# A change to a kernel

A Trainium2 kernel in raw Bass. Each change is traced through the code before it is run; then its result is given, and at the end why.

## The inputs

From the reference program:

~~~python
D_MODEL = 1024
BATCH = 1
SEQ = 256
DEPTH = 1
HEAD_DIM = 64
DSA_HEADS = 16
DSA_KV_DIM = 64
IDX_HEADS = 8
IDX_DIM = 32
DSA_TOPK = 256
NSA_HEADS = 16
NSA_KV_HEADS = 2
NSA_GROUP = NSA_HEADS // NSA_KV_HEADS
CMP_BLOCK = 32
CMP_STRIDE = 16
SEL_BLOCK = 64
SEL_TOPN = 4
WINDOW = 512
SSD_INNER = 2 * D_MODEL
SSD_HEAD_DIM = 64
SSD_HEADS = SSD_INNER // SSD_HEAD_DIM
SSD_GROUPS = 4
SSD_HPG = SSD_HEADS // SSD_GROUPS
SSD_STATE = 128
SSD_CONV_DIM = SSD_INNER + 2 * SSD_GROUPS * SSD_STATE
CONV_WIDTH = 4
SSD_CHUNK = 128
D_FF = 4 * D_MODEL
Q_BLOCK = 128
EPS = 1e-6
NEG = -1e30
IN_SPLITS = (DSA_HEADS * HEAD_DIM, DSA_KV_DIM, DSA_KV_DIM, IDX_HEADS * IDX_DIM, IDX_DIM, IDX_HEADS,
             NSA_HEADS * HEAD_DIM, 6 * NSA_KV_HEADS * HEAD_DIM, 3 * NSA_HEADS,
             SSD_INNER, SSD_CONV_DIM, SSD_HEADS, 3 * D_MODEL)
D_IN = sum(IN_SPLITS)
DEPTH_2 = 2
EPS_RMS = 1e-6
EPS_LN = 1e-5
W_CONV = D_MODEL
CONV_K = 31
W_POOL = D_MODEL
POOL_WINDOWS = (2, 4, 8, 16)
def setup_inputs(seed=0):
    out = dict(first_inputs(seed))
    for name, value in second_inputs(seed + 1).items():
        if name != "x":
            out[name + "_2"] = value
    return out
def setup_inputs(seed=0):
    import zlib
    import numpy as np
    out = dict(_drawn_inputs(seed))
    spreads = {}
    factors = {'dsa_q_norm': 8.0,
     'dsa_k_norm': 8.0,
     'nsa_q_norm': 8.0,
     'nsa_k_norm': 8.0,
     'nsa_cmp_pos': 8.0,
     'ssd_conv_b': 3.809,
     'ssd_d': 6.833,
     'ssd_norm_g': 5.202,
     'norm2_g': 3.207,
     'norm_even_2': 7.798,
     'conv_a_b_2': 61.642,
     'ln_a_g_2': 64.0,
     'ln_a_b_2': 64.0,
     'pool_b_2': 31.372,
     'pool_scale_2': 2.826,
     'norm_odd_2': 39.04,
     'conv_c_b_2': 36.08,
     'b_rg_2': 195.674,
     'b_ig_2': 64.0,
     'final_norm_2': 23.088}
    for name, (base, spread) in spreads.items():
        noise = np.random.default_rng([zlib.crc32(name.encode()), seed]).standard_normal(out[name].shape)
        drawn = base * np.exp(spread * noise) if base else spread * noise
        out[name] = jnp.asarray(drawn.astype(out[name].dtype))
    for name, factor in factors.items():
        out[name] = (out[name] * factor).astype(out[name].dtype)
    return out
~~~

## The kernel

This version passes the check below. Parts that the changes do not touch are left out, as marked.

~~~python
from contextlib import ExitStack
import concourse.bass as bass
from concourse import mybir
F32 = mybir.dt.float32
F32R = mybir.dt.float32r
ALU = mybir.AluOpType
ACT = mybir.ActivationFunctionType
AX = mybir.AxisListType
P = 128
S = 256
NT = S // P
D = 1024
# ... lines 13 to 15 left out
MARK = -3e38
TOPK = 64
SCALE = HD ** -0.5
N_CMP = 15
# ... lines 20 to 24 left out
RING = 5
HIS = 3
AHEAD = 2
TOK = 408
# ... lines 29 to 39 left out
PHASES = [("iq", 2, 8), ("ik", 1, 8), ("dk", 1, 8), ("kc", 1, 8), ("vc", 1, 8), ("ks", 1, 8), ("kw", 1, 8),
          ("dq", 8, 8), ("nq", 8, 8), ("xbc", 24, 8), ("sz", 16, 8), ("mg", 24, 8),
# ... lines 42 to 58 stand in the diff
WCMP = 80
RL, IDX = 96, 100
IQ, IKZ = 112, 114
XW, HST = 112, 116
# ... lines 63 to 69 stand in the diff
    jobs = {name: [("job", name, i) for i in range(n)] for name, n, _ in PHASES}
    def squared(q, projections, tag=None):
        for c, job in enumerate(projections):
# ... lines 73 to 88 left out
    for n, job in enumerate(HEAD):
# ... lines 90 to 106 left out
    for n, job in enumerate(jobs["dq"] + jobs["nq"]):
# ... lines 108 to 149 left out
    at = 0
    for n, job in enumerate(wide):
# ... lines 152 to 182 left out
    pool, a_gate, even_yb = jobs["pool"], jobs["a_gate"], jobs["even_yb"]
    val_glu, b_val = jobs["val_glu"], jobs["b_val"]
    first = val_glu[0:6]
# ... lines 186 to 188 left out
    LATE_EVEN, done = val_glu[0:6], -1
    conv, columns = 0, 0
    for job in first + jobs["b_gate"] + pool[0:4] + a_gate[0:4] + pool[4:8] + a_gate[4:8]:
# ... lines 192 to 214 left out
    for c in range(8):
        out += ([even_yb[5 + c // 2]] if c in (0, 2, 4) else []) + [("lnout", c)]
        if c >= 3:
# ... lines 218 to 256 stand in the diff
    order = [s for s in out if s[0] == "job"]
# ... lines 258 to 270 left out
def psum_tenants(steps):
    turns = {"proj": [], "score": [], "turn": [], "pv": [], "mean": []}
    where = {}
    def add(group, key, readers):
        where[key] = (group, len(turns[group]))
        turns[group].append(readers)
# ... lines 277 to 287 stand in the diff
        elif k == "uA":
            add("score", s, "A")
        elif k in ("vcmp", "pT", "sB", "btr"):
# ... lines 291 to 297 left out
        elif k in ("norm", "acum", "ynorm"):
            add("mean", s, "A")
        elif k == "qsq":
            add("pv", s, "A")
        elif k == "ln":
            add("mean", s, "A")
# ... lines 304 to 310 stand in the diff
    blocks, first = {}, {}
    at = 0
# ... lines 313 to 315 left out
        first[s], blocks[s] = at, n
# ... lines 317 to 319 left out
    milestone, used, filled_at = 0, {}, {}
# ... lines 321 to 326 left out
        filled_at[s] = milestone
    with ExitStack() as ctx:
        def sb(name, shape):
            return ctx.enter_context(nc.sbuf_tensor(name, shape, F32))
# ... lines 331 to 333 left out
        def sem(name):
            if name not in sems:
                sems[name] = ctx.enter_context(nc.semaphore(name))
            return sems[name]
# ... lines 338 to 351 left out
        root = sb("root", [P, 2, S])
        rinv = sb("rinv", [P, S])
# ... lines 354 to 369 left out
        ones = sb("ones", [P, P])
# ... lines 371 to 377 left out
        gates = sb("gates", [P, NT, 48])
        sp = sb("sp", [P, 6, 76])
        dta = sb("dta", [P, 64])
# ... lines 381 to 387 stand in the diff
        wtmp = kk_w[:, :, :, :].rearrange("p a b s -> p a (b s)")[:, :, 0:272]
        bank = {"proj": [psum(f"p_proj{i}", [P, 512]) for i in range(3)],
                "score": [psum(f"p_score{i}", [P, 512]) for i in range(2)],
                "turn": [psum("p_turn", [P, 512])]}
# ... lines 392 to 397 stand in the diff
        read = {(g, e): sem(f"{g}_read_{'act' if e == 'A' else 'dve'}") for g in turns for e in "AD"}
        w_in = [sem(f"w_in{i}") for i in range(RING)]
        def A(c, n=1):
            return arena[:, c, :] if n == 1 else arena[:, c:c + n, :]
        def R(c):
            return arena_r[c // 4][:, c % 4, :]
        def flat(c, n):
            return arena[:, c:c + n, :].rearrange("p c s -> p (c s)")
        wtok = flat(WTOK, 13)[:, 0:8 * TOK].rearrange("p (k n) -> p k n", k=8)
        wcmp = flat(WCMP, 8).rearrange("p (v m e) -> p v m e", v=2, m=16)
        kcp = flat(KCP, 4)[:, 0:2 * 32 * N_CMP].rearrange("p (v m g n) -> p v m g n", v=2, m=16, g=2)
        ikz = arena[:, IKZ:IKZ + 4, :]
# ... lines 410 to 415 stand in the diff
        def gate_of(j):
            if j < 16:
                return A((MGA if j < 8 else MGB) + j % 8)
# ... lines 419 to 425 stand in the diff
            return bank[g][n % slots[g]][:, 0:256 if g == "mean" else 512]
        def turn(key):
            return where[key][1]
        def readers_done(eng, key):
            g, n = where[key]
            prev = n - slots[g]
            if prev >= 0:
                for e in turns[g][prev]:
                    eng.wait_ge(read[g, e], sum(e in r for r in turns[g][:prev + 1]))
        def was_read(eng, key, reader="A"):
            g, n = where[key]
            eng.wait_ge(read[g, reader], sum(reader in r for r in turns[g][:n + 1]))
# ... lines 438 to 496 left out
        def _(sp_eng):
            sp_eng.dma_start(par[:, :], cols).then_inc(sem("par_in"), 16)
            for c in range(0, 8, 2):
                sp_eng.dma_start(arena[:, XT + c:XT + c + 2, :], x_t[:, c:c + 2, :]).then_inc(sem(f"x_in{c}"), 16)
            for u in range(n_units):
                if u == RING:
                    sp_eng.dma_start(wtok, w_tok).then_inc(sem("wtok_in"), 16)
# ... lines 504 to 509 stand in the diff
                sp_eng.wait_ge(sem("hf_ready"), 8 * HF_ROUND[4] + c + 2)
                sp_eng.dma_start(out[:, c:c + 2, :], arena[:, HF + c:HF + c + 2, :]).then_inc(sem("stored"), 16)
            sp_eng.wait_ge(sem("stored"), 64)
        @block.gpsimd
        def _(pool):
            consts = sem("consts")
            counts, last = {}, []
            def note(semaphore):
                n = str(semaphore.name)
                counts[n] = counts.get(n, 0) + 1
                last[:] = [semaphore, counts[n]]
            def settle():
                if last:
                    pool.wait_ge(*last)
                    last.clear()
            def link(ins):
                ins.then_inc(sem("pool_chain"), 1)
                note(sem("pool_chain"))
                settle()
# ... lines 529 to 549 left out
            for s in steps:
# ... lines 551 to 601 left out
                elif k == "winsum":
# ... lines 603 to 608 left out
                    while reach < w:
                        dst = wtmp[:, flip, :]
# ... lines 611 to 619 left out
        def _(act):
            act.dma_start(row[:, :], rows).then_inc(sem("row_in"), 16)
            counts, last = {}, []
            def note(semaphore):
                n = str(semaphore.name)
                counts[n] = counts.get(n, 0) + 1
                last[:] = [semaphore, counts[n]]
            def settle():
                if last:
                    act.wait_ge(*last)
                    last.clear()
            def link(ins):
                ins.then_inc(sem("act_chain"), 1)
                note(sem("act_chain"))
                settle()
            def take(key):
                act.wait_ge(filled[where[key][0]], turn(key) + 1)
                return slot(key)
            act.preload_act_table(ACT.Sqrt)
# ... lines 639 to 647 stand in the diff
                    ps = take(s)
                    act.activation(root[:, 0, :], ps, ACT.Sqrt, bias=small[:, 0:1]).then_inc(read["mean", "A"], 1); note(read["mean", "A"])
                elif k == "tok":
                    ps = take(s)
                    act.activation(tok[:, s[1], :], ps[:, 0:TOK], ACT.Copy).then_inc(read["score", "A"], 1); note(read["score", "A"])
                elif k == "softplus":
                    act.wait_ge(read["score", "A"], 2)
# ... lines 655 to 657 left out
                    act.activation(ea[:, :], row[:, 32:64], ACT.Exp).then_inc(sem("ea_ready"), 1); note(sem("ea_ready"))
# ... lines 659 to 795 left out
                elif k == "ln":
                    ps = take(s)
                    act.activation(root[:, 1, :], ps, ACT.Copy).then_inc(read["mean", "A"], 1); note(read["mean", "A"])
                elif k == "lnv":
                    ps = take(s)
                    act.activation(root[:, 0, :], ps, ACT.Sqrt, bias=small[:, 1:2]).then_inc(read["mean", "A"], 1); note(read["mean", "A"])
                elif k == "lnout":
                    c = s[1]
                    act.wait_ge(sem("ln_z"), c + 1)
                    link(act.activation(A(AC + c), A(AC + c), ACT.Identity, bias=half[:, 8 + c:9 + c],
                                        scale=half[:, c:c + 1]))
# ... lines 807 to 813 stand in the diff
                    was_read(act, ("uB", 8 + c // 2), "D")
                    if c == 0:
                        act.wait_ge(read["proj", "D"], gate_reads[15])
                    if c >= 3:
                        act.wait_ge(sem("ysum_done"), c - 2)
                    act.activation(th[:, c % 3, :], A(XB + c), ACT.Square).then_inc(sem("ysq_ready"), 1); note(sem("ysq_ready"))
                elif k == "ffsq":
                    j = s[1]
                    was_read(act, ("job", "ff1", j), "D")
# ... lines 823 to 828 stand in the diff
                        act.wait_ge(sem("scaled"), LATE.index(s) + 1)
                    else:
                        act.wait_ge(filled["proj"], filled_at[s])
                    ps = slot(s)[:, 0:S]
                    done = read["proj", "A"]
                    if name == "pool":
                        act.activation(A(HF + j), ps, ACT.Identity, bias=half[:, 56 + j:57 + j],
                                       scale=col("pool_s", j)).then_inc(done, 1); note(done)
                    elif name == "iq":
                        act.activation(A(IQ + j), ps, ACT.Copy).then_inc(done, 1); note(done)
                    elif name == "ik":
# ... lines 840 to 842 left out
                        ins.then_inc(done, 1); note(done)
                    elif name in ("dk", "kc", "vc", "ks", "kw"):
                        to = {"dk": DK, "kc": KC, "vc": VC, "ks": KS, "kw": KW}[name]
                        act.activation(A(to), ps, ACT.Copy).then_inc(done, 1); note(done)
                    elif name in ("dq", "nq"):
                        n = j if name == "dq" else 8 + j
                        act.activation(A((DQ if name == "dq" else NQ) + j), ps, ACT.Copy)
# ... lines 850 to 859 stand in the diff
                        act.activation(gate_of(j), ps, ACT.Tanh, scale=0.5).then_inc(done, 1); note(done)
                    elif name == "val_glu":
                        c = j // 2
                        if j % 2 == 0:
                            act.activation(A(VA + c), ps, ACT.Copy, scale=0.5).then_inc(done, 1); note(done)
                        else:
                            act.activation(A(TA + c), ps, ACT.Tanh, scale=0.5).then_inc(done, 1); note(done)
                    elif name == "b_val":
# ... lines 868 to 870 left out
                        act.activation(bv[:, j, 16:16 + S], ps, ACT.Copy, scale=1.0 / WINDOWS[j // 2]).then_inc(done, 1); note(done)
                    elif name in ("sz", "a_gate", "b_gate", "gate"):
                        b = ths[0]
                        ths[0] += 1
# ... lines 875 to 893 stand in the diff
            def note(semaphore):
                n = str(semaphore.name)
                counts[n] = counts.get(n, 0) + 1
                last[:] = [semaphore, counts[n]]
            def settle():
                if last:
                    dve.wait_ge(*last)
                    last.clear()
            def link(ins):
                ins.then_inc(sem("dve_chain"), 1)
                note(sem("dve_chain"))
                settle()
            def pair(ins):
                ins.then_inc(sem("dve_chain"), 1)
                note(sem("dve_chain"))
                dve.wait_ge(sem("dve_chain"), counts[str(sem("dve_chain").name)] - 1)
            def take(key):
                dve.wait_ge(filled[where[key][0]], turn(key) + 1)
                return slot(key)
# ... lines 913 to 935 left out
            for s in steps:
# ... lines 937 to 945 left out
                elif k == "halves":
# ... lines 947 to 951 left out
                    link(dve.tensor_scalar(par[:, AT["ssd_cb"]:AT["ssd_cb"] + 24],
                                           par[:, AT["ssd_cb"]:AT["ssd_cb"] + 24], 0.5, None, ALU.mult))
                    link(dve.tensor_tensor(half[:, 56:64], par[:, AT["pool_b"]:AT["pool_b"] + 8],
                                           par[:, AT["pool_s"]:AT["pool_s"] + 8], ALU.mult))
                    link(dve.tensor_tensor(half[:, 52:53], col("dk_g"), col("dq_g"), ALU.mult))
                    link(dve.tensor_scalar(half[:, 53:56], par[:, AT["nk_g"]:AT["nk_g"] + 3], col("nq_g"), None,
# ... lines 958 to 971 stand in the diff
                    src, hi, lo, _, _ = parts[tag]
# ... lines 973 to 978 left out
                elif k == "scale":
                    job = s[1]
                    dve.wait_ge(filled["proj"], filled_at[job])
                    ps = slot(job)[:, 0:S]
                    dve.tensor_tensor(ps, ps, rinv[:, :], ALU.mult).then_inc(sem("scaled"), 1); note(sem("scaled"))
                elif k == "ffr":
                    j = s[1]
                    job = ("job", "ff1", j)
                    dve.wait_ge(filled["proj"], filled_at[job])
                    if j >= 4:
                        dve.wait_ge(sem("ffs_ready"), j - 3)
                    dve.scalar_tensor_tensor(out=A(FFR + j % 4), in0=slot(job)[:, 0:S], scalar=0.0, in1=rinv[:, :],
                                             op0=ALU.max, op1=ALU.mult)\
                        .then_inc(read["proj", "D"], 1); note(read["proj", "D"])
# ... lines 993 to 999 stand in the diff
                    part_remainder(dve, s[1], s[2]).then_inc(sem(f"lo_{s[1]}"), 1)
# ... lines 1001 to 1005 left out
                elif k == "softplus":
# ... lines 1007 to 1029 left out
                    link(dve.scalar_tensor_tensor(out=acc, in0=acc, scalar=1.0, in1=y, op0=ALU.add, op1=ALU.mult))
                    link(dve.tensor_scalar(y, sp[:, 0, :], 0.0, None, ALU.max))
# ... lines 1032 to 1037 stand in the diff
                                                 scalar=-1.0, in1=ea[:, :], op0=ALU.mult, op1=ALU.mult)\
# ... lines 1039 to 1043 left out
                elif k == "cmp_in":
# ... lines 1045 to 1047 left out
                    at = AT["cmp_pos"] + 32 * v + 16 * a
# ... lines 1049 to 1061 left out
                elif k == "qap":
# ... lines 1063 to 1067 left out
                    for half_in in range(2):
                        a = 64 * half_in
                        for half_out in ((half_in,) if i == 0 else (0, 1)):
                            b = 64 * half_out
                            dst = kk[b:b + 64, half_out, :] if i == 0 else kk[b:b + 64, half_in, half_out, :]
# ... lines 1073 to 1147 left out
                elif k == "sA":
                    i = s[1]
                    t, c, kk, q, mask, v, gate = soft(i)
# ... lines 1151 to 1155 left out
                    for h in range(2):
                        n = 32 * t + (0 if gate is None else 16) + 2 * c + h
                        ins = dve.tensor_tensor_reduce(out=x[:, h, :], in0=ps[:, h, :], in1=mask[:, t, 0:kl],
                                                       scale=nrq[:, n:n + 1], scalar=-MARK, op0=ALU.add, op1=ALU.min,
                                                       accum_out=srow[:, i % 4, 2 + h:3 + h])
                    ins.then_inc(read["score", "D"], 1); note(read["score", "D"])
                elif k == "sR":
                    i = s[1]
                    t, c, _, _, _, _, gate = soft(i)
                    dve.wait_ge(sem("e_ready"), i + 1)
                    ins = dve.reciprocal(srow[:, i % 4, 6:8], srow[:, i % 4, 4:6])
                    if gate is not None:
                        link(ins)
                        gt = gates[:, t, :].rearrange("p (h j) -> p h j", j=3)[:, 2 * c:2 * c + 2, gate]
                        ins = dve.tensor_tensor(srow[:, i % 4, 6:8], srow[:, i % 4, 6:8], gt, ALU.mult)
                    ins.then_inc(sem("scale_ready"), 1); note(sem("scale_ready"))
# ... lines 1172 to 1180 stand in the diff
                        ins = dve.scalar_tensor_tensor(out=dst[:, back:S], in0=ps[:, 0:S - back], scalar=w,
                                                       in1=dst[:, back:S], op0=ALU.mult, op1=ALU.add)
                        if tap < 2:
                            link(ins)
                    ins.then_inc(read["proj", "D"], 1); note(read["proj", "D"])
# ... lines 1186 to 1204 left out
                elif k == "uB":
# ... lines 1206 to 1217 left out
                    for cc in range(2):
                        c = 2 * hq + cc
                        ins = dve.tensor_tensor(A(XB + c)[:, P * t:P * t + P], ps[:, P * cc:P * cc + P],
                                                A(SZ + c)[:, P * t:P * t + P], ALU.mult)
# ... lines 1222 to 1228 stand in the diff
                    if s[1] == 0:
# ... lines 1230 to 1254 left out
                elif k == "ln":
                    was_read(dve, s)
                    for c in range(8):
                        ins = dve.tensor_tensor(A(AC + c), A(AC + c), root[:, 1, :], ALU.subtract)
                    link(ins)
                    for c in range(8):
# ... lines 1261 to 1269 stand in the diff
                    link(dve.scalar_tensor_tensor(out=A(SQ + c), in0=A(SQ + c), scalar=1.0, in1=A(AC + c),
                                                  op0=ALU.add, op1=ALU.mult))
# ... lines 1272 to 1301 stand in the diff
                    was_read(dve, s)
                    if s[1] == "sz" and s[2] == 0:
                        dve.wait_ge(sem("kk_ready"), 4)
                    dve.scalar_tensor_tensor(out=A(to), in0=th[:, b % 3, :], scalar=1.0, in1=slot(s)[:, 0:S],
                                             op0=ALU.add, op1=ALU.mult).then_inc(read["proj", "D"], 1)
                    note(read["proj", "D"])
                elif k == "job" and s[1] == "pool":
                    j = s[2]
                    was_read(dve, s)
# ... lines 1311 to 1317 stand in the diff
                    done = read["proj", "D"]
                    mine = sum("D" in r for r in turns["proj"][:turn(s) + 1])
                    if name == "br_dsa":
                        dve.wait_ge(sem("mg_ready"), j + 1)
                        dve.tensor_tensor(A(MGA + j), ps, A(MGA + j), ALU.mult).then_inc(done, 1); note(done)
                    elif name in ("br_nsa", "br_ssd"):
                        dve.wait_ge(sem("mg_ready"), (9 if name == "br_nsa" else 17) + j)
                        dve.tensor_tensor(sqb[:, 0, :], ps, gate_of((8 if name == "br_nsa" else 16) + j), ALU.mult).then_inc(done, 1); note(done)
                        dve.wait_ge(done, mine)
# ... lines 1327 to 1335 left out
        def _(pe):
            pe.wait_ge(sem("zeros"), SMALL_ZEROS)
            seen = set()
            for s in steps:
# ... lines 1340 to 1343 left out
                elif k == "nsum":
# ... lines 1345 to 1349 left out
                    mm = pe.matmul(slot(key), mean_d[:, :], A((HF0 if q == 0 else HF) + c),
# ... lines 1351 to 1353 left out
                elif k == "tok":
# ... lines 1355 to 1358 left out
                    for c in range(8):
                        pe.wait_ge(sem("hf_ready"), c + 1)
                        mm = pe.matmul(slot(s)[:, 0:TOK], A(HF0 + c)[:, P * t:P * t + P], wtok[:, c, :],
# ... lines 1362 to 1499 left out
                elif k == "uA":
# ... lines 1501 to 1503 left out
                    for h in range(4):
                        n = 32 * t + 4 * hq + h
                        mm = pe.matmul(slot(s)[:, P * h:P * h + P], dta[:, n:n + 1].to_broadcast([P, P]),
                                       upper[:, :], start=True, stop=True)
                    mm.then_inc(filled["score"], 1)
                elif k == "uB":
# ... lines 1510 to 1516 left out
                    for h in range(4):
                        head = 4 * hq + h
                        o = slot(s)[64 * (h % 2):64 * (h % 2) + 64, P * (h // 2):P * (h // 2) + P]
                        mm = pe.matmul(o, xd[t][:, 64 * head:64 * head + 64], sbuf_s[:, i % 4, P * h:P * h + P],
                                       start=True, stop=(t == 0), skip_group_check=True)
                        if t == 1:
                            mm = pe.matmul(o, hst[:, 64 * head:64 * head + 64], sbuf_t[:, i % 2, P * h:P * h + P],
                                           start=False, stop=True, skip_group_check=True)
                    mm.then_inc(sem("pv_done"), 1)
                elif k == "ysum":
# ... lines 1527 to 1531 left out
                    pe.matmul(slot(key), mean_d[:, :], th[:, c % 3, :], start=(c == 0), stop=(c == 15),
                              skip_group_check=True).then_inc(filled["mean"] if c == 15 else sem("ysum_done"), 1)
                elif k in ("ln", "lnv"):
# ... lines 1535 to 1537 left out
                    for c in range(8):
                        if k == "lnv":
                            pe.wait_ge(sem("lsq_ready"), c + 1)
# ... lines 1541 to 1552 stand in the diff
                    fresh = tag not in seen
                    if name not in PLAIN:
                        seen.add(tag)
                    if name == "b_val":
                        pe.wait_ge(sem("hf_ready"), 8 * HF_ROUND[2] + 8)
                        rhs = [A(HF + c) for c in range(8)]
# ... lines 1559 to 1568 stand in the diff
                        b = b0 + c
                        u = b // 8
                        if name in PLAIN:
                            if b % 8 == 0:
                                pe.wait_ge(w_in[u % RING], 16 * (u // RING + 1))
                            mm = pe.matmul(slot(s)[:, 0:S], ring[:, u % RING, b % 8, :], rhs[c],
                                           start=(c == 0), stop=(c == n - 1))
                        else:
# ... lines 1577 to 1584 left out
                            mm = pe.matmul(slot(s)[:, 0:S], w_lo, hi, start=False, stop=(c == n - 1))
                        if b % 8 == 7 or c == n - 1:
                            mm.then_inc(filled["proj"], 1)
def kernel(**inputs):
# ... lines 1589 to 1594 left out
    (dq, dk, dv, iq, ik, iw, nq, nkv, ng, sz, xbc, dt, mg) = [w[:, cuts[i]:cuts[i + 1]] for i in range(13)]
    kc, vc, ks, vs, kw, vw = [nkv[:, 128 * i:128 * i + 128] for i in range(6)]
# ... lines 1597 to 1600 left out
    val, glu, a_gate, b_val, b_gate = [even[:, 1024 * i:1024 * i + 1024] for i in range(5)]
    odd = a["w_in_odd_2"][0]
    weights = {
        "iq": tiles(iq), "ik": tiles(np.concatenate([ik] * 4, axis=1)), "dk": tiles(np.concatenate([dk, dk], axis=1)),
        "kc": tiles(kc), "vc": tiles(vc), "ks": tiles(ks), "kw": tiles(kw), "dq": tiles(dq), "nq": tiles(nq),
        "xbc": tiles(xbc), "sz": tiles(sz), "mg": tiles(mg),
        "br_dsa": tiles(a["w_br_dsa"][0]), "br_nsa": tiles(a["w_br_nsa"][0]), "br_ssd": tiles(a["w_br_ssd"][0]),
        "w_out": tiles(a["w_out"][0]), "ff1": tiles(a["w_ff1"][0]), "ff2": tiles(a["w_ff2"][0]),
        "val_glu": np.stack([tiles(val), tiles(glu)], axis=1).reshape(16, 8, 128, 128),
# ... lines 1610 to 1616 stand in the diff
    for s in schedule():
        if s[0] == "job":
            parts.append(weights[s[1]][s[2]])
    stream = np.concatenate(parts, axis=0)
# ... lines 1621 to 1626 stand in the diff
        return np.concatenate([v, v]).reshape(128, 1)
    pos = a["nsa_cmp_pos"][0].reshape(64, 64).T
# ... lines 1629 to 1642 left out
    }
# ... lines 1644 to 1650 stand in the diff
    out = nc.dram_tensor("out_t", (128, 8, 256), F32, kind="ExternalOutput").ap()
    program(nc, *aps, out)
# ... lines 1653 to 1655 left out
~~~

## The check

Each version is built for the chip and then run in the instruction-level simulator with its race detector on. The run must end, and the outputs must be finite and agree with the reference within bounds. A version can fail by a data race, a semaphore race, a deadlock, NaN or inf, wrong values, a read of memory that it has not written, or a refusal by the build. The simulator fills memory that was never written with NaN and refuses most reads of bytes that still belong to an earlier tile.

## Change 1, to the kernel above

~~~diff
--- before.py
+++ after.py
@@ -42,17 +42,17 @@
           ("br_dsa", 8, 8), ("br_nsa", 8, 8), ("br_ssd", 8, 16), ("w_out", 8, 8),
           ("ff1", 32, 8), ("ff2", 8, 32), ("val_glu", 16, 8), ("b_val", 8, 8), ("b_gate", 8, 8),
           ("a_gate", 8, 8), ("pool", 8, 2), ("even_yb", 8, 8), ("even_ya", 8, 8), ("xr", 12, 8), ("gate", 12, 8),
-          ("rg_ig", 24, 1), ("odd_out", 8, 12)]
-ON_VECTOR = {"br_dsa", "br_nsa", "br_ssd", "w_out", "ff1", "ff2", "even_yb", "even_ya", "odd_out"}
-TWICE = {"xbc", "xr", "sz", "a_gate", "b_gate", "gate"}
-LATE_TAG = {"iq": "h0u", "ik": "h0u", "dk": "h0u", "kc": "h0u", "vc": "h0u", "ks": "h0u", "kw": "h0u", "val_glu": "h2u", "xr": "h3u"}
+          ("odd_out", 8, 12)]
+ON_VECTOR = {"br_dsa", "br_nsa", "br_ssd", "w_out", "ff1", "ff2", "even_yb", "even_ya", "xr", "odd_out"}
+TWICE = {"xbc", "sz", "a_gate", "b_gate", "gate"}
+LATE_TAG = {"iq": "h0u", "ik": "h0u", "dk": "h0u", "kc": "h0u", "vc": "h0u", "ks": "h0u", "kw": "h0u", "val_glu": "h2u"}
 HEAD = [("job", "iq", 0), ("job", "iq", 1), ("job", "ik", 0), ("job", "dk", 0), ("job", "kc", 0), ("job", "vc", 0),
         ("job", "ks", 0), ("job", "kw", 0)]
-LATE = HEAD + [("job", "val_glu", j) for j in range(6)] + [("job", "xr", j) for j in range(12)]
+LATE = HEAD + [("job", "val_glu", j) for j in range(6)]
 GAIN = {"h0u": "norm1", "y": "ssd_g", "h1": "norm2", "h2u": "even_g", "h3u": "odd_g"}
 ADDED_BY = {"h1": "w_out", "h2u": "ff2", "h3u": "even_ya"}
 HF_ROUND = {0: 0, 2: 1, 3: 2, 4: 3}
-PLAIN = {"b_val", "pool", "rg_ig"}
+PLAIN = {"b_val", "pool"}
 XT, HH, HL, DQ, NQ, SZ, XB, MGA, MGB, XD = 0, 8, 16, 24, 32, 40, 56, 80, 88, 96
 KCP, DK, KC, VC, KS, KW = 40, 44, 45, 46, 47, 48
 WTOK, HF0 = 56, 69
@@ -63,7 +63,7 @@
 HF = 116
 FFH, FFL, FFR, FFS = 24, 56, 88, 92
 UB, VA, TA, AC, GA, GB, BV, DP, YA, YB, YAL, YBL, SQ = 24, 33, 41, 49, 57, 65, 73, 82, 90, 98, 106, 33, 114
-XC, U2, H3L, GG, LA, W1, H3H, LYH, LYL = 24, 36, 84, 60, 72, 96, 108, 36, 72
+XC, U2, WG, H3L, GG, LA, W1, H3H, LYH, LYL = 24, 36, 48, 84, 60, 72, 96, 108, 36, 72
 ARENA = 124
 def schedule():
     out = []
@@ -218,39 +218,41 @@
             out.append(("split", "ya", c - 3))
     out += [("split", "ya", c) for c in range(5, 8)]
     squared(3, jobs["even_ya"], "h3u")
-    xr, rg_ig = jobs["xr"], jobs["rg_ig"]
     for j in range(12):
-        out.append(xr[j])
+        out.append(jobs["xr"][j])
         if j == 0:
             out += [("nsum", 3, 7), ("norm", 3)]
-        elif j not in (6, 10):
-            out.append(("scale", xr[j - 1]))
-        if j in (5, 9, 11):
-            out.append(("scale", xr[j]))
+        else:
+            out.append(("oconv", j - 1))
         if 2 <= j < 10:
             out += [("hf", 3, j - 2), ("split", "h3", j - 2)]
-        if j >= 1 and j not in (6, 10):
-            out.append(("oconv", j - 1))
-        if j in (5, 9):
-            out.append(("oconv", j))
-            for h in range(j - 5, j - 1):
-                out += [rg_ig[2 * h], rg_ig[2 * h + 1], ("lw", h)]
-        if j >= 6:
-            out.append(("lru", j - 6))
-    out.append(("oconv", 11))
-    for h in range(8, 12):
-        out += [rg_ig[2 * h], rg_ig[2 * h + 1], ("lw", h)]
+        if j == 11:
+            out += [("uroot", h) for h in range(9)]
+        if j >= 2:
+            out.append(("rgi", j - 2))
+        if j >= 3:
+            out.append(("lw", j - 3))
+    gate = jobs["gate"]
     for j in range(12):
-        out.append(jobs["gate"][j])
+        out.append(gate[j])
         if j == 0:
-            out += [("uroot", h) for h in range(12)]
-        if j >= 1:
-            out.append(("scan", j - 1))
-        if j >= 2:
-            out.append(("scanout", j - 2))
-        if j < 6:
-            out.append(("lru", 6 + j))
-    out += [("scan", 11), ("scanout", 10), ("scanout", 11)] + [("split", "ly", c) for c in range(12)]
+            out += [("oconv", 11), ("lw", 9), ("gact", gate[0]), ("rgi", 10)]
+        elif j == 1:
+            out += [("lw", 10), ("gact", gate[1])]
+        else:
+            if j == 2:
+                out += [("rgi", 11)]
+            out += [("scan", j - 2), ("gact", gate[j])]
+            if j == 2:
+                out += [("lw", 11)]
+            if j == 5:
+                out += [("uroot", h) for h in range(9, 12)]
+            if j >= 3:
+                out.append(("scanout", j - 3))
+            if j >= 4:
+                out.append(("split", "ly", j - 4))
+    out += [("scan", 10), ("scanout", 9), ("split", "ly", 8), ("scan", 11), ("scanout", 10), ("split", "ly", 9),
+            ("scanout", 11), ("split", "ly", 10), ("split", "ly", 11)]
     squared(4, jobs["odd_out"])
     out += [("nsum", 4, 7), ("norm", 4)] + [("hf", 4, c) for c in range(8)] + [("store",)]
     at, splits = 0, {}
@@ -277,11 +279,13 @@
     for s in steps:
         k = s[0]
         if k == "job":
-            add("proj", s, "D" if s[1] in ON_VECTOR else "AD" if s[1] in TWICE or s[1] == "rg_ig" and s[2] % 2 else "A")
+            add("proj", s, "D" if s[1] in ON_VECTOR else "AD" if s[1] in TWICE else "A")
         elif k in ("tok", "cmp_mm", "idx", "st"):
             add("score", s, "A")
         elif k in ("sA", "pA", "cbt"):
             add("score", s, "D")
+        elif k == "rgi":
+            add("score", s, "AD")
         elif k == "qm":
             if s[1] == 0:
                 add("mean", ("qroot",), "A")
@@ -304,7 +308,7 @@
         elif k == "lnv":
             add("mean", s, "A")
     return where, turns
-def program(nc, x_t, w_stream, w_tok, w_cmp, cols, rows, out):
+def program(nc, x_t, w_stream, w_tok, w_cmp, w_rgi, cols, rows, out):
     steps = schedule()
     where, turns = psum_tenants(steps)
     slots = {"proj": 3, "score": 2, "turn": 1, "pv": 1, "mean": 1}
@@ -381,7 +385,7 @@
         ea = sb("ea", [P, 32])
         ac = sb("ac", [P, 96])
         dec = sb("dec", [P, 32])
-        half = sb("half", [P, 160])
+        half = sb("half", [P, 172])
         m8 = sb("m8", [P, 8])
         srow = sb("srow", [P, 4, 8])
         crow = row[:, 0:48].rearrange("p (r h) -> p r h", r=3)
@@ -392,6 +396,7 @@
         bank["pv"] = [psum("p_pv", [P, 512])]
         bank["mean"] = [psum("p_mean", [P, 512])]
         xth = bank["mean"][0][:, 0:S]
+        rin = bank["mean"][0][:, S:2 * S]
         filled = {g: sem(f"{g}_filled") for g in turns}
         gate_reads = [sum("D" in r for r in turns["proj"][:where[s][1] + 1]) for s in steps
                       if s[0] == "job" and s[1] in ("sz", "a_gate", "b_gate", "gate")]
@@ -410,6 +415,7 @@
         xd = [flat(XD + 8 * t, 8) for t in range(NT)]
         xw, hst = flat(XW, 4), flat(HST, 8)
         ub = flat(UB, 9)[:, 0:8 * (S + 30)].rearrange("p (c s) -> p c s", c=8)
+        wrgi = flat(WG, 12).rearrange("p (h m n) -> p h m n", h=12, m=2)
         bv = flat(BV, 9)[:, 0:8 * (S + 16)].rearrange("p (c s) -> p c s", c=8)
         def col(name, i=0):
             return par[:, AT[name] + i:AT[name] + i + 1]
@@ -419,7 +425,7 @@
             return [kk_w[:, 0, 0, :], kk_w[:, 0, 1, :], kk_w[:, 1, 0, :], kk_w[:, 1, 1, :],
                     caus[:, 0, :], caus[:, 1, :], sqb[:, 1, :], root[:, 1, :]][j - 16]
         def lru_sum(h):
-            at = (bank["score"] + bank["turn"] + bank["pv"])[h // 2 % 4]
+            at = (bank["turn"] + bank["pv"] + bank["score"])[h // 2 % 4]
             return at[:, S * (h % 2):S * (h % 2) + S]
         def slot(key):
             g, n = where[key]
@@ -504,6 +510,9 @@
                     sp_eng.dma_start(wcmp, w_cmp).then_inc(sem("wcmp_in"), 16)
                 if u >= RING:
                     sp_eng.wait_ge(filled["proj"], used[u - RING])
+                if u == first["job", "even_ya", 5] // 8:
+                    sp_eng.wait_ge(sem("yaf_ready"), 8)
+                    sp_eng.dma_start(flat(WG, 12), w_rgi).then_inc(sem("wrgi_in"), 16)
                 sp_eng.dma_start(ring[:, u % RING, :, :].rearrange("p k n -> p (k n)"),
                                  w_stream[u]).then_inc(w_in[u % RING], 16)
             for c in range(0, 8, 2):
@@ -639,9 +648,9 @@
             act.wait_ge(sem("zeros"), SMALL_ZEROS)
             ths = [0]
             for s in steps:
-                if s in LATE:
+                if s in LATE or s[0] == "job" and s[1] == "gate":
                     continue
-                if s[0] == "scale":
+                if s[0] in ("scale", "gact"):
                     s = s[1]
                 k = s[0]
                 if k == "norm":
@@ -807,7 +816,7 @@
                     act.activation(A(SQ + c), A(AC + c), ACT.Tanh).then_inc(sem("ln_tanh"), 1); note(sem("ln_tanh"))
                 elif k == "uroot":
                     h = s[1]
-                    act.wait_ge(sem("la_ready"), h + 1)
+                    act.wait_ge(sem("u_ready"), h + 1)
                     act.activation(A(U2 + h), A(U2 + h), ACT.Sqrt).then_inc(sem("usqrt"), 1); note(sem("usqrt"))
                 elif k == "ysq":
                     c = s[1]
@@ -823,6 +832,18 @@
                     if j >= 4:
                         act.wait_ge(sem("lo_ff"), j - 3)
                     act.activation(A(FFS + j % 4), A(FFR + j % 4), ACT.Square).then_inc(sem("ffs_ready"), 1); note(sem("ffs_ready"))
+                elif k == "rgi":
+                    h = s[1]
+                    ps = take(s)
+                    rg, ig = ps[:, 0:S], ps[:, S:2 * S]
+                    act.activation(rg, rg, ACT.Tanh, bias=half[:, 16 + h:17 + h], scale=0.5)
+                    act.activation(ig, ig, ACT.Tanh, bias=half[:, 28 + h:29 + h], scale=0.5)\
+                        .then_inc(sem("rgi_tanh"), 1); note(sem("rgi_tanh"))
+                    settle()
+                    act.activation(A(U2 + h), rg, ACT.Tanh, bias=half[:, 40 + h:41 + h],
+                                   scale=half[:, 40 + h:41 + h]).then_inc(sem("u_ready"), 1); note(sem("u_ready"))
+                    act.activation(A(LA + h), rg, ACT.Exp, bias=half[:, 160 + h:161 + h],
+                                   scale=half[:, 160 + h:161 + h]).then_inc(read["score", "A"], 1); note(read["score", "A"])
                 elif k == "job" and s[1] not in ON_VECTOR:
                     _, name, j = s
                     if s in LATE:
@@ -850,10 +871,9 @@
                         if n >= 2:
                             act.wait_ge(sem("qm_done"), n - 1)
                         act.activation(sqb[:, n % 2, :], ps, ACT.Square).then_inc(done, 1); note(done)
-                    elif name in ("xbc", "xr"):
-                        w = half[:, 64 + 4 * j + 3:65 + 4 * j + 3] if name == "xbc" else col("odd_cw", 4 * j + 3)
-                        act.activation(A((XB if name == "xbc" else XC) + j), ps, ACT.Identity, scale=w,
-                                       bias=col("ssd_cb" if name == "xbc" else "odd_cb", j)).then_inc(done, 1); note(done)
+                    elif name == "xbc":
+                        act.activation(A(XB + j), ps, ACT.Identity, scale=half[:, 64 + 4 * j + 3:65 + 4 * j + 3],
+                                       bias=col("ssd_cb", j)).then_inc(done, 1); note(done)
                     elif name == "mg":
                         if j >= 16:
                             was_read(act, ("sA", 47), "D")
@@ -875,19 +895,6 @@
                         if b >= 3:
                             act.wait_ge(read["proj", "D"], gate_reads[b - 3])
                         act.activation(th[:, b % 3, :], ps, ACT.Tanh, scale=0.5).then_inc(done, 1); note(done)
-                    elif name == "rg_ig":
-                        h = j // 2
-                        if j % 2 == 0:
-                            act.activation(A(U2 + h), ps, ACT.Tanh, bias=half[:, 16 + h:17 + h], scale=0.5)\
-                                .then_inc(done, 1); note(done)
-                            settle()
-                            link(act.activation(A(U2 + h), A(U2 + h), ACT.Tanh, bias=half[:, 40 + h:41 + h],
-                                                scale=half[:, 40 + h:41 + h]))
-                            act.activation(A(LA + h), A(U2 + h), ACT.Identity, bias=ones[:, 0:1])\
-                                .then_inc(sem("la_ready"), 1); note(sem("la_ready"))
-                        else:
-                            act.activation(ps, ps, ACT.Tanh, bias=half[:, 28 + h:29 + h], scale=0.5)\
-                                .then_inc(done, 1); note(done)
         @block.vector
         def _(dve):
             counts, last = {}, []
@@ -958,14 +965,16 @@
                                            ALU.mult))
                 elif k == "norm":
                     was_read(dve, s)
-                    link(dve.reciprocal(rinv[:, :], root[:, 0, :]))
+                    link(dve.reciprocal(rin if s[1] == 4 else rinv[:, :], root[:, 0, :]))
                 elif k == "hf":
                     _, q, c = s
+                    if c == 0 and q < 4:
+                        link(dve.tensor_scalar(rin, rinv[:, :], 1.0, None, ALU.mult))
                     if q == 0:
                         dve.wait_ge(sem("par_in"), 16)
                     g = {0: "norm1", 2: "even_g", 3: "odd_g", 4: "final_g"}[q]
                     dve.scalar_tensor_tensor(out=A((HF0 if q == 0 else HF) + c), in0=A(XT + c), scalar=col(g, c),
-                                             in1=rinv[:, :], op0=ALU.mult, op1=ALU.mult)\
+                                             in1=rin, op0=ALU.mult, op1=ALU.mult)\
                         .then_inc(sem("hf_ready"), 1); note(sem("hf_ready"))
                 elif k == "lo":
                     _, tag, c = s
@@ -993,7 +1002,7 @@
                 elif k == "mgr":
                     j = s[1]
                     dve.wait_ge(sem("mg_ready"), 17 + j)
-                    link(dve.tensor_tensor(gate_of(16 + j), gate_of(16 + j), rinv[:, :], ALU.mult))
+                    link(dve.tensor_tensor(gate_of(16 + j), gate_of(16 + j), rin, ALU.mult))
                 elif k == "wsplit" and not on_gpsimd(s[1]):
                     remainder(dve, s[1]).then_inc(sem("w_lo_dve"), 1); note(sem("w_lo_dve"))
                 elif k == "split" and parts[s[1]][4] == "D":
@@ -1032,6 +1041,7 @@
                     link(dve.scalar_tensor_tensor(out=sp[:, 5, :], in0=acc, scalar=2.0, in1=y,
                                                   op0=ALU.mult, op1=ALU.add))
                     link(dve.tensor_scalar(half[:, 40:52], sp[:, 5, 64:76], 2.0, None, ALU.mult))
+                    link(dve.tensor_scalar(half[:, 160:172], sp[:, 5, 64:76], -4.0, None, ALU.mult))
                     dve.wait_ge(sem("ea_ready"), 1)
                     for t in range(NT):
                         dve.scalar_tensor_tensor(out=dta[:, 32 * t:32 * t + 32], in0=sp[:, 5, 32 * t:32 * t + 32],
@@ -1172,9 +1182,15 @@
                 elif k in ("xconv", "oconv"):
                     j = s[1]
                     job = ("job", "xbc" if k == "xconv" else "xr", j)
-                    was_read(dve, job)
                     ps = slot(job)
                     dst = A((XB if k == "xconv" else XC) + j)
+                    if k == "xconv":
+                        was_read(dve, job)
+                    else:
+                        dve.wait_ge(filled["proj"], filled_at[job])
+                        link(dve.tensor_tensor(ps[:, 0:S], ps[:, 0:S], rinv[:, :], ALU.mult))
+                        link(dve.tensor_scalar(dst, ps[:, 0:S], col("odd_cw", 4 * j + 3), col("odd_cb", j),
+                                               ALU.mult, ALU.add))
                     for tap in range(3):
                         w = half[:, 64 + 4 * j + tap:65 + 4 * j + tap] if k == "xconv" else col("odd_cw", 4 * j + tap)
                         back = 3 - tap
@@ -1222,7 +1238,7 @@
                     ins.then_inc(read["pv", "D"], 1); note(read["pv", "D"])
                 elif k == "ynorm":
                     was_read(dve, s)
-                    link(dve.reciprocal(rinv[:, :], root[:, 0, :]))
+                    link(dve.reciprocal(rin, root[:, 0, :]))
                 elif k == "econv":
                     c, eighth = s[1] // 8 * 2, s[1] % 8
                     sums = (bank["score"] + bank["turn"] + bank["pv"])[c // 2]
@@ -1261,9 +1277,9 @@
                         dve.tensor_tensor(A(SQ + c), A(AC + c), A(AC + c), ALU.mult).then_inc(sem("lsq_ready"), 1); note(sem("lsq_ready"))
                 elif k == "lnv":
                     was_read(dve, s)
-                    link(dve.reciprocal(rinv[:, :], root[:, 0, :]))
+                    link(dve.reciprocal(rin, root[:, 0, :]))
                     for c in range(8):
-                        dve.tensor_tensor(A(AC + c), A(AC + c), rinv[:, :], ALU.mult).then_inc(sem("ln_z"), 1); note(sem("ln_z"))
+                        dve.tensor_tensor(A(AC + c), A(AC + c), rin, ALU.mult).then_inc(sem("ln_z"), 1); note(sem("ln_z"))
                 elif k == "lnout":
                     c = s[1]
                     dve.wait_ge(sem("ln_tanh"), c + 1)
@@ -1272,30 +1288,27 @@
                     dve.scalar_tensor_tensor(out=A(SQ + c), in0=A(SQ + c), scalar=0.5, in1=A(GA + c),
                                              op0=ALU.mult, op1=ALU.mult)\
                         .then_inc(sem("yaf_ready"), 1); note(sem("yaf_ready"))
-                elif k == "lru":
-                    h = s[1]
-                    dve.wait_ge(sem("la_ready"), h + 1)
-                    link(dve.reciprocal(lru_sum(h), A(LA + h)))
-                    link(dve.tensor_scalar(A(LA + h), lru_sum(h), 2.0, -1.0, ALU.mult, ALU.add))
-                    link(dve.tensor_tensor(lru_sum(h), lru_sum(h), A(W1 + h), ALU.mult))
                 elif k == "lw":
                     h = s[1]
-                    job = ("job", "rg_ig", 2 * h + 1)
-                    was_read(dve, job)
-                    dve.scalar_tensor_tensor(out=A(W1 + h), in0=slot(job)[:, 0:S], scalar=1.0, in1=A(XC + h),
-                                             op0=ALU.add, op1=ALU.mult).then_inc(read["proj", "D"], 1); note(read["proj", "D"])
+                    was_read(dve, ("rgi", h))
+                    ig = slot(("rgi", h))[:, S:2 * S]
+                    link(dve.scalar_tensor_tensor(out=ig, in0=ig, scalar=1.0, in1=A(XC + h), op0=ALU.add, op1=ALU.mult))
+                    dve.scalar_tensor_tensor(out=A(W1 + h), in0=A(LA + h), scalar=1.0, in1=ig,
+                                             op0=ALU.add, op1=ALU.mult).then_inc(read["score", "D"], 1); note(read["score", "D"])
                 elif k == "scanout":
                     h = s[1]
                     dve.wait_ge(read["proj", "D"], gate_reads[32 + h])
-                    dve.scalar_tensor_tensor(out=A(GG + h), in0=lru_sum(h), scalar=0.5, in1=A(GG + h),
+                    dve.scalar_tensor_tensor(out=A(GG + h), in0=lru_sum(h), scalar=0.25, in1=A(GG + h),
                                              op0=ALU.mult, op1=ALU.mult)\
                         .then_inc(sem("lyf_ready"), 1); note(sem("lyf_ready"))
                 elif k == "scan":
                     h = s[1]
                     dve.wait_ge(sem("usqrt"), h + 1)
-                    link(dve.tensor_tensor(lru_sum(h), lru_sum(h), A(U2 + h), ALU.mult))
+                    link(dve.tensor_tensor(lru_sum(h), A(W1 + h), A(U2 + h), ALU.mult))
                     link(dve.tensor_tensor_scan(lru_sum(h), A(LA + h), lru_sum(h), 0.0, ALU.mult, ALU.add))
-                elif k == "job" and s[1] in ("sz", "a_gate", "b_gate", "gate"):
+                elif k == "job" and s[1] in ("sz", "a_gate", "b_gate") or k == "gact":
+                    if k == "gact":
+                        s = s[1]
                     to = {"sz": SZ, "a_gate": GA, "b_gate": GB, "gate": GG}[s[1]] + s[2]
                     b = ths[0]
                     ths[0] += 1
@@ -1311,7 +1324,7 @@
                     dve.scalar_tensor_tensor(out=A(GB + j), in0=A(HF + j), scalar=0.5, in1=A(GB + j),
                                              op0=ALU.mult, op1=ALU.mult)\
                         .then_inc(sem("ybf_ready"), 1); note(sem("ybf_ready"))
-                elif k == "job" and s[1] in ON_VECTOR and s[1] != "ff1":
+                elif k == "job" and s[1] in ON_VECTOR and s[1] not in ("ff1", "xr"):
                     _, name, j = s
                     dve.wait_ge(filled["proj"], filled_at[s])
                     ps = slot(s)[:, 0:S]
@@ -1541,12 +1554,20 @@
                         mm = pe.matmul(slot(s), mean_d[:, :], A((AC if k == "ln" else SQ) + c),
                                        start=(c == 0), stop=(c == 7))
                     mm.then_inc(filled["mean"], 1)
+                elif k == "rgi":
+                    h = s[1]
+                    readers_done(pe, s)
+                    pe.wait_ge(sem("wrgi_in"), 16)
+                    was_read(pe, ("job", "xr", h), "D")
+                    for m in range(2):
+                        mm = pe.matmul(slot(s)[:, S * m:S * m + S], wrgi[:, h, m, :], A(XC + h), start=True, stop=True)
+                    mm.then_inc(filled["score"], 1)
                 elif k == "job":
                     _, name, j = s
                     n, b0 = blocks[s], first[s]
                     readers_done(pe, s)
                     tag = {"br_dsa": "dsa", "br_nsa": "nsa", "br_ssd": "y", "w_out": "mix", "ff1": "h1", "ff2": "ff", "val_glu": "h2", "b_val": "h2",
-                           "b_gate": "h2", "a_gate": "h2", "even_yb": "yb", "even_ya": "ya", "xr": "h3", "gate": "h3",
+                           "b_gate": "h2", "a_gate": "h2", "even_yb": "yb", "even_ya": "ya", "xr": "h3u", "gate": "h3",
                            "odd_out": "ly"}.get(name, "h0")
                     if s in LATE:
                         tag = LATE_TAG[name]
@@ -1559,10 +1580,6 @@
                     elif name == "pool":
                         pe.wait_ge(sem("dp_ready"), 2 * (j // 2) + 2)
                         rhs = [A(DP + 2 * (j // 2)), A(DP + 2 * (j // 2) + 1)]
-                    elif name == "rg_ig":
-                        if j % 2 == 0:
-                            was_read(pe, ("job", "xr", j // 2), "D")
-                        rhs = [A(XC + j // 2)]
                     else:
                         rhs = [(parts[tag][1](c), parts[tag][2](c)) for c in range(n)]
                     for c in range(n):
@@ -1610,7 +1627,6 @@
         "b_val": tiles(b_val), "b_gate": tiles(b_gate), "a_gate": tiles(a_gate),
         "pool": a["pool_w_2"][0].reshape(4, 2, 128, 2, 128).transpose(0, 3, 1, 2, 4).reshape(8, 2, 128, 128),
         "even_ya": tiles(a["w_out_even_2"][0][:D]), "even_yb": tiles(a["w_out_even_2"][0][D:]), "xr": tiles(odd[:, :1536]), "gate": tiles(odd[:, 1536:]),
-        "rg_ig": np.stack([a["w_rg_2"][0], a["w_ig_2"][0]], axis=1).reshape(24, 1, 128, 128),
         "odd_out": tiles(a["w_out_odd_2"][0]),
     }
     parts = []
@@ -1621,6 +1637,7 @@
     stream = np.ascontiguousarray(stream.reshape(-1, 8, 128, 128).transpose(0, 2, 1, 3)).reshape(-1, 128, 1024)
     w_tok = np.concatenate([iw, ng, dt, dv, vs, vw], axis=1).reshape(8, 128, TOK).transpose(1, 0, 2)
     w_cmp = a["nsa_cmp_w"][0].reshape(2, 16, 2, 64, 64).transpose(2, 3, 0, 1, 4).reshape(128, 2, 16, 64)
+    w_rgi = np.stack([a["w_rg_2"][0], a["w_ig_2"][0]], axis=1).transpose(2, 0, 1, 3).reshape(128, 3072)
     def chunks(v):
         return v.reshape(-1, 128).T
     def twice(v):
@@ -1644,7 +1661,7 @@
     cols = np.concatenate([columns[name] for name, _ in COLUMNS], axis=1)
     rows = np.broadcast_to(np.concatenate([a["ssd_dt_bias"], a["ssd_a_log"]], axis=1), (128, 64))
     x_t = a["x"][0].T.reshape(8, 128, 256).transpose(1, 0, 2)
-    arrays = {"x_t": x_t, "w_stream": stream, "w_tok": w_tok, "w_cmp": w_cmp, "cols": cols, "rows": rows}
+    arrays = {"x_t": x_t, "w_stream": stream, "w_tok": w_tok, "w_cmp": w_cmp, "w_rgi": w_rgi, "cols": cols, "rows": rows}
     arrays = {k: np.ascontiguousarray(v) for k, v in arrays.items()}
     nc = bacc.Bacc("TRN2", target_bir_lowering=False, num_devices=1)
     aps = [nc.dram_tensor(k, v.shape, mybir.dt.from_np(v.dtype), kind="ExternalInput").ap() for k, v in arrays.items()]
~~~

### Trace

1. Hunks in diff order.
   - Tables: `rg_ig` leaves PHASES and PLAIN; `xr` moves to ON_VECTOR and leaves TWICE, LATE and LATE_TAG; new `WG` = 48.
   - Schedule: the odd tail now has `rgi`, `lw`, `gact`, `uroot`, `scan`, `scanout` and `split ly`.
   - PSUM: `rgi` becomes a "score" tenant "AD"; `rin` is columns 256 to 511 of the mean bank; `lru_sum` goes turn, pv, score0, score1.
   - Memory: `half` grows to 172; `wrgi` is an arena view filled by a new SP DMA with semaphore `wrgi_in`.
   - ACT: the `rgi` branch, gate deferral to `gact`, `uroot` on `u_ready`, `xr` and `rg_ig` branches gone.
   - DVE: `rin` in norm 4, hf, mgr, ynorm and lnv; `half[:,160:172]`; `oconv` scales and seeds itself; `lw`, `scan`, `scanout` changed; `lru` gone.
   - PE: an `rgi` branch, `xr` tag "h3u". Host: `w_rgi` added.

2. Host layout. Stacking gives [h, m, k, n] = (12, 2, 128, 128); `transpose(2, 0, 1, 3)` gives [k, h, m, n], reshaped (128, 3072). `flat(WG, 12)` is 12*256 = 3072 columns and `wrgi` splits it h=12, m=2, n=128. The array dictionary order matches `program(nc, x_t, w_stream, w_tok, w_cmp, w_rgi, cols, rows, out)`. The stream loses 24 blocks, exactly 3 units, so 8-block alignment holds.

3. Does the DMA into chunks 48 to 59 overwrite live data? They cover TA+7, AC (49 to 56) and GA 57 to 59. The last reads of AC and GA are in `lnout`, ending in `.then_inc(sem("yaf_ready"), 1)`; ACT's tanh of AC precedes it through `ln_tanh`. SP waits `yaf_ready` 8, after all eight. TA+7 fed the convolution input, before AC+7 existed. Later maps XC 24-35, U2 36-47, GG 60-71, LA 72-83, H3L 84-91, W1 96-107, H3H 108-115 avoid 48-59. The address of the `h3u` parts is in left-out lines.

4. Can that SP wait block the ring? At the unit of even_ya 5, SP has already waited for the filling of the unit five earlier, even_ya 0. That job needs all eight `ya` splits, hence `yaf_ready` 8. No cycle. PE waits `wrgi_in` 16, met by the one DMA.

5. Does the `xr` accounting balance? Tenants are now "D". ACT skips them through `s[1] not in ON_VECTOR`; the generic DVE job branch excludes them; `oconv` increments `read["proj","D"]` once. oconv 0 runs at j=1, after norm 3 at j=0 wrote `rinv`. oconv 11 comes at gate j=0 before gact 0, matching turn order xr11, gate0. The old ACT seed `w3*x + cb` is now `tensor_scalar(dst, ps[:, 0:S], ..., ALU.mult, ALU.add)` after a linked multiply by `rinv`; both scalars are fp32. Both new instructions are linked before the taps.

6. The rgi slots and order. PE rgi h stands after job xr h+2 and waits for oconv h, which DVE reaches at j=h+1. Its score slot needs lw h-2, placed at j=h+1. First: rgi 0 at j=2, lw 0 at j=3. Middle: rgi 5 at j=7 needs lw 3 at j=6. Last: rgi 10 at gate 0 needs oconv 10 and lw 8, both at xr 11; rgi 11 at gate 2 needs oconv 11 and lw 9, both at gate 0. lw 10 at gate 1 needs ACT's rgi 10 at gate 0; lw 11 stands after rgi 11. Gate 1 and 2 reuse the slots of xr 10 and 11, already released. No cycle appears.

7. Is the ACT rgi chain ordered? Two tanh run in place, the second increments `rgi_tanh`, and `settle()` waits before `rg` is read again. ScalarE's queue is strict FIFO by the Trainium skill's page "PSUM — Partial Sum Buffer", which alone would be issue order; the following wait names the later of the two in-order instructions. Exp releases "A" last, so `was_read(dve, ("rgi", h))` covers `ig` and LA. `lw` then increments "D" after its linked first half.

8. Does gate deferral break `th`? ACT and DVE both skip the gate job itself and act at `gact`, in the order 0 to 11, so b runs 32 to 43 on both. `gate_reads` is built from the jobs in the same order. DVE waits ACT's read and ACT waits `gate_reads[b - 3]`. scanout h stands after gact h.

9. Algebra. With t the tanh of the recurrence gate and s = `sp[:,5]`, u = tanh(2s(1+t)) = (1-a)/(1+a), a = exp(-4s(1+t)). The new scale and bias are -4s, so LA = a. Old code formed (1+a)/2 * W1; new W1 is (a+1)(ti+1)xc, twice that, and the output factor goes from 0.5 to 0.25. sqrt(1-a*a) = (1+a)sqrt(u) still holds. Columns 160 to 171 are written by a linked DVE instruction before `dta`, far ahead of rgi.

10. uroot and scan. uroot 0 to 8 at xr 11 follow rgi 8 at xr 10; uroot 9 to 11 at gate 5 follow rgi 11 at gate 2. scan 0 at gate 2 and scan 9 at gate 11 find `usqrt` reachable. lru_sum(4) is in score0, written at gate 6 after lw 11 on DVE, which follows ACT's and PE's last score use. lru_sum(8) reuses turn at gate 10; scanout 0 was at gate 3. A split of `ly` c overwrites U2+c and LA+c only, after scanout c, whose scan has read them.

11. Is `rin` legal and undisturbed? The Trainium skill's PSUM page says a VectorE instruction given two PSUM tensor inputs reads the second as zeros. hf takes A and `rin`; lnv takes AC and `rin`; mgr takes SBUF gates and `rin`. The `oconv`, `lw`, `scan` and `scanout` operations also have at most one.

12. The same page says two engines on one bank and quadrant collide even at disjoint columns, so can PE or ACT touch the mean bank while `rin` is in use? After hf 0, the acum path needs tok, which waits for `hf_ready`, and dq and xbc need h0 splits of all chunks. After ynorm, the next sum needs w_out, which needs every br_ssd and mgr. After hf 2, ln needs outputs of later work; after lnv, nsum 3 needs even_ya, hence all `ya`. After hf 3, nsum 4 needs odd_out, whose inputs need gates fed by h3. After norm 4 nothing follows. `mean` is read by ACT before each DVE write, closed by `was_read(dve, s)`. The uses of `xth` are left out; its natural place, the xbc path, lies after hf 0 and before ynorm.

13. Is `rinv` still right where kept? lnv and ynorm no longer overwrite it. The late scales read the q=0 and q=2 values, ffr q=1, oconv q=3. hf copies it at c=0 by `link(dve.tensor_scalar(rin, ...))` before its first use. Norm 4 writes `rin` and hf 4 skips the copy.

14. Weighing. No printed line gives a fault. The riskiest new access is `rin` sharing the mean bank with PE sums; it is closed by `was_read(dve, s)` and the data chains of step 12. Next is the WG DMA over AC and GA, closed by `sp_eng.wait_ge(sem("yaf_ready"), 8)`. Doubt remains in the left-out uses of `xth` and the `h3u` addresses. The forecast is a pass.

Verdict before the run: it passes the check (chance of passing: 80 in 100).

### Result

The version passed the check. It also gave the right result on a Trainium2 chip.

## Why change 1 passed

A near version failed with a data race:

~~~text
PsumBankConflict: PSUM bank conflict (core 0): PE WRITE(p_score0) and the earlier DVE WRITE(p_score0) both use PSUM bank 3, partitions 0-31, and nothing orders them: the earlier instruction is DVE instruction #1404 and engine PE is only synchronized with DVE instructions through #1399.
Prior Instruction I-7187 : DVE TensorTensor wait:S[usqrt]>=1 out=[dt.float32@p_score0_set:[[512, 128], [1, 256]]] in=[dt.float32@arena_set+24576:[[31744, 128], [1, 256]], dt.float32@arena_set+9216:[[31744, 128], [1, 256]]] op=AluOpType.mult  update:S[dve_chain]++1
[cut]
~~~

From that version to this one:

~~~diff
--- before.py
+++ after.py
@@ -426,5 +426,5 @@
                     caus[:, 0, :], caus[:, 1, :], sqb[:, 1, :], root[:, 1, :]][j - 16]
         def lru_sum(h):
-            at = (bank["score"] + bank["turn"] + bank["pv"])[h // 2 % 4]
+            at = (bank["turn"] + bank["pv"] + bank["score"])[h // 2 % 4]
             return at[:, S * (h % 2):S * (h % 2) + S]
         def slot(key):
~~~

The easiest break is the first scan writing a PSUM bank that PE still fills. At gate j=2 the schedule emits `("rgi", 11)`, then `("scan", 0)`, and `("lw", 11)` only afterwards. So scan 0 on DVE has waited for `usqrt` 1, not for rgi 11. The near version put `lru_sum(0)` in the first score bank. Its message shows that write: wait `usqrt` >= 1, inputs at 24576 = 96*256 (W1) and 9216 = 36*256 (U2), output `p_score0`. The message does not name the PE instruction; likely it is a matmul of rgi 11, since `lw` 10 had already waited for rgi 10. PE's waits reached DVE instruction #1399 only, short of #1404.

Here `(bank["turn"] + bank["pv"] + bank["score"])[h // 2 % 4]` sends h = 0, 1 to turn and 2, 3 to pv. Score0 is first written by scan 4 at gate j=6, after `lw` 11, whose `was_read(dve, ("rgi", h))` puts PE's and ACT's last score accesses behind DVE. The rule comes from the message and the skill's PSUM page: two engines may not share a bank and quadrant unordered. In the kernel before the change the old order was safe because `rg_ig` used proj banks and no rgi matmul wrote score.

The trace in hindsight. The forecast was right. Step 10 decided it: it placed `lru_sum(4)` in score0 at gate 6 after lw 11. It never asked why scan 0, which DVE reaches at gate 2 before lw 11 and with no wait for rgi 11, must stay off score0, so the purpose of the reordering was not stated; scans 1 to 3 come after lw 11 on DVE. Step 14 ranked `rin` in the mean bank as riskiest instead. Steps 3, 12 and 13 rest partly on left-out lines: the `h3u` addresses, the uses of `xth` and the placing of the late `scale` steps. The pass and the chip run show no fault there for this schedule.

To carry over. When new matmul tenants are added to a PSUM group whose banks other code also borrows as scratch by direct index, find each borrowed write in each bank and check that its engine has already waited for the filling and reads of the last tenant ahead of it in that bank.
